# A change to a kernel

A Trainium2 kernel in Tile for eight cores. Each change is traced through the code before it is run; then its result is given, and at the end why.

## The inputs

From the reference program:

~~~python
D_MODEL = 1024
BATCH = 1
SEQ = 256
DEPTH = 2
GRID_W = 64
CTX_LEN = 256
MIX_WIDTH = D_MODEL
M_HEADS = 4
M_DV = MIX_WIDTH // (2 * M_HEADS)
M_DK = M_DV // 2
M_CHUNK = 128
A_HEADS = 8
A_KV_HEADS = 2
A_GROUP = A_HEADS // A_KV_HEADS
A_DH = (MIX_WIDTH - M_HEADS * M_DV) // A_HEADS
Q_BLOCK = 128
ROPE_THETA = 10000.0
D_FF = ((8 * D_MODEL // 3 + 127) // 128) * 128
N_EXPERTS = 8
TOP_K = 2
D_FF_EXPERT = 7 * D_MODEL // 2
EPS = 1e-6
SPLIT_SIZES = (M_HEADS * M_DK, M_HEADS * M_DK, M_HEADS * M_DV, M_HEADS * M_DV, 4 * M_HEADS,
               A_HEADS * A_DH, A_KV_HEADS * A_DH, A_KV_HEADS * A_DH)
D_IN = sum(SPLIT_SIZES)
kernel_name = 'hybrid_mlstm_gqa_moe_dit_prefix'
_drawn_inputs = setup_float32
def setup_float32(seed: int = 0) -> dict:
    key = jax.random.key(0)
    ks = jax.random.split(key, 26)
    D = D_MODEL
    n_dense = (DEPTH + 1) // 2
    n_moe = DEPTH // 2
    def nrm(k, shape, scale):
        return jax.random.normal(k, shape, jnp.float32) * scale
    f_bias = jnp.linspace(3.0, 6.0, M_HEADS, dtype=jnp.float32)
    mlstm_gate_b = jnp.concatenate([
        nrm(ks[8], (DEPTH, M_HEADS), 0.1),
        f_bias + nrm(ks[9], (DEPTH, M_HEADS), 0.1),
        nrm(ks[10], (DEPTH, M_HEADS), 0.1),
        f_bias + nrm(ks[11], (DEPTH, M_HEADS), 0.1)], axis=-1)
    return {
        'x': nrm(ks[0], (BATCH, SEQ, D), 1.0),
        'c': nrm(ks[1], (BATCH, D), 1.0),
        'ctx': nrm(ks[2], (BATCH, CTX_LEN, D), 1.0),
        'c_ctx': nrm(ks[3], (D,), 1.0),
        'ada_w': nrm(ks[4], (DEPTH, D, 6 * D), 0.5 * D ** -0.5),
        'ada_b': nrm(ks[5], (DEPTH, 6 * D), 0.02),
        'norm1_w': 1.0 + nrm(ks[6], (DEPTH, D), 0.02),
        'norm2_w': 1.0 + nrm(ks[7], (DEPTH, D), 0.02),
        'w_in': nrm(ks[12], (DEPTH, D, D_IN), D ** -0.5),
        'mlstm_gate_b': mlstm_gate_b,
        'mlstm_norm_w': 1.0 + nrm(ks[13], (DEPTH, M_HEADS * M_DV), 0.02),
        'q_norm_w': 1.0 + nrm(ks[14], (DEPTH, A_DH), 0.02),
        'k_norm_w': 1.0 + nrm(ks[15], (DEPTH, A_DH), 0.02),
        'w_out': nrm(ks[16], (DEPTH, MIX_WIDTH, D), MIX_WIDTH ** -0.5),
        'ffn_w_gate': nrm(ks[17], (n_dense, D, D_FF), D ** -0.5),
        'ffn_w_up': nrm(ks[18], (n_dense, D, D_FF), D ** -0.5),
        'ffn_w_down': nrm(ks[19], (n_dense, D_FF, D), D_FF ** -0.5),
        'moe_router': nrm(ks[20], (n_moe, D, N_EXPERTS), D ** -0.5),
        'moe_w_gate': nrm(ks[21], (n_moe, N_EXPERTS, D, D_FF_EXPERT), D ** -0.5),
        'moe_w_up': nrm(ks[22], (n_moe, N_EXPERTS, D, D_FF_EXPERT), D ** -0.5),
        'moe_w_down': nrm(ks[23], (n_moe, N_EXPERTS, D_FF_EXPERT, D), D_FF_EXPERT ** -0.5),
        'final_norm_w': 1.0 + nrm(ks[24], (D,), 0.02),
    }
def setup_float32(seed=0):
    import zlib
    import numpy as np
    out = dict(_drawn_inputs(seed))
    spreads = {}
    factors = {'norm1_w': 3.885,
     'norm2_w': 4.067,
     'mlstm_norm_w': 6.29,
     'q_norm_w': 8.0,
     'k_norm_w': 8.0,
     'final_norm_w': 2.856}
    for name, (base, spread) in spreads.items():
        noise = np.random.default_rng([zlib.crc32(name.encode()), seed]).standard_normal(out[name].shape)
        drawn = base * np.exp(spread * noise) if base else spread * noise
        out[name] = jnp.asarray(drawn.astype(out[name].dtype))
    for name, factor in factors.items():
        out[name] = (out[name] * factor).astype(out[name].dtype)
    return out
def setup_inputs():
    return {k: jnp.asarray(v).astype(jnp.bfloat16) for k, v in setup_float32(0).items()}
~~~

## The kernel

This version passes the check below. Parts that the changes do not touch are left out, as marked.

~~~python
from contextlib import ExitStack
import ml_dtypes
import numpy as np
from concourse import mybir
import concourse.bass as bass
BF = mybir.dt.bfloat16
F32 = mybir.dt.float32
F16 = mybir.dt.float16
ALU = mybir.AluOpType
ACT = mybir.ActivationFunctionType
AX = mybir.AxisListType
C = ("core_a", "core_b", "hbm")
GROUPS = [list(range(8))]
# ... lines 14 to 27 left out
def _consts():
# ... lines 29 to 41 left out
    t = np.arange(256)
    row = (t // 64).astype(np.float32)
    col = (t % 64).astype(np.float32)
    inv = (10000.0 ** (-np.arange(16, dtype=np.float32) / 16)).astype(np.float32)
    ang = np.concatenate([row[:, None] * inv, col[:, None] * inv], 1)
    cos, sin = np.cos(ang).astype(np.float32), np.sin(ang).astype(np.float32)
    pc = np.zeros((8, 128, 144), np.float32)
    pair = (np.arange(128) % 64) // 2
    for r in range(8):
        tt = slice(32 * r, 32 * r + 32)
        pc[r, :, 0:32] = cos[tt][:, pair].T
        pc[r, :, 32:64] = 1.0
        pc[r, :, 64:96] = sin[tt][:, pair].T
        h, d = r // 2, r % 2
        pc[r, 64 + d * 8 + h, 140] = 1.0
        pc[r, 64 + d * 8 + 4 + h, 141] = 1.0
        pc[r, 96 + d * 8 + 4 + h, 142] = 1.0
        pc[r, :, 130 + r] = 1.0
        for g in range(16):
            isf = (g // 4) % 2
            pc[r, g, 138] = 1.0 - isf
            pc[r, g, 139] = isf
    c["pc"] = pc
    al = np.zeros((2, 512, 512), bool)
    i = np.arange(256)
    for d in range(2):
        tri = (i[:, None] <= i[None, :]) if d == 0 else (i[:, None] >= i[None, :])
        al[d, :256, :256] = tri
        al[d, 256:, 256:] = tri
        al[d, 256:, :256] = True
    A = al.astype(np.float32)
    st = A.reshape(2, 4, 128, 512).transpose(0, 2, 1, 3).reshape(2, 128, 2048)
# ... lines 74 to 80 stand in the diff
    V, S, G, T = nc.vector, nc.scalar, nc.gpsimd, nc.tensor
    cst = _consts()
    dr = {k: nc.inline_tensor(np.ascontiguousarray(v), name="cst_" + k) for k, v in cst.items()}
    pid = nc.sync.partition_id()
    es = ExitStack()
    with es:
        P1 = es.enter_context(tc.tile_pool(name="persist", bufs=1))
        PS = es.enter_context(tc.tile_pool(name="ps", bufs=7, space=bass.MemoryType.PSUM))
        SL = es.enter_context(tc.tile_pool(name="slots", bufs=8))
        es.enter_context(tc.manual_schedule())
        es2 = ExitStack()
        AP_ = es2.enter_context(tc.tile_pool(name="acts", bufs=1))
        def bank(name):
            return PS.tile([128, 512], F32, name=name, tag="bank")
        def slot(name):
            return SL.tile([128, 6144], BF, name=name, tag="slot")
        def gate(t):
            G.memset(t[0:1, 0:1], 0.0)
        def exchange(parts, after=None, before=None):
            with tc.collective(replica_groups=GROUPS, shared_outs=[p[0] for p in parts], sems=len(parts)) as cc:
                if before is not None:
                    before()
                for j, (d, s_, kw) in enumerate(parts):
                    cc.remote_dma_broadcast_einops(d, s_, remote_sem=cc.sems[j], **kw)
                if after is not None:
                    after()
                for j, (d, s_, kw) in enumerate(parts):
                    cc.wait_inc(cc.sems[j], 16, acquire=[d])
        vc = AP_.tile([16, 128], BF, name="vc")
        vrows = AP_.tile([112, 128], BF, name="vrows")
        vrows2 = AP_.tile([96, 128], BF, name="vrows2")
        xin = AP_.tile([64, 1024], BF, name="xin", tag="hm")
# ... lines 113 to 116 left out
        def rows(t, at, n, ap):
            G.dma_start(out=t[at:at + n, :], in_=ap)
# ... lines 119 to 128 left out
        def load_win(i, ts, which, c0=0, c1=768, k0=0, k1=8):
            w = kp(ins["w_in"][i])
            b = (1552, 0, 768)[which]
            load(kview(ts[which], 768)[:, k0:k1, c0:c1], w[:, k0:k1, b + c0:b + c1])
# ... lines 133 to 146 left out
        S.preload_act_table_set("silu_and_others")
# ... lines 148 to 169 left out
        iotaf = f32c[:, 512:768]
        identb, onesb, ltrib = bfc[:, 0:128], bfc[:, 128:256], bfc[:, 768:896]
        ropeC, ropeS, gsel, eoh = pcs[:, 0:64], pcs[:, 64:128], pcs[64:128, 140:143], pcs[:, 130:138]
# ... lines 173 to 176 left out
        def zero(ps, n=512):
            T.matmul(ps[:, 0:n], lhsT=zr[:, 512:640], rhs=zr[:, 0:n], start=True, stop=True, skip_group_check=True)
        wbank = PS.tile([128, 512], F32, name="wbank", tag="wbank", bufs=1)
        def warm(n):
            for _ in range(n):
                T.matmul(wbank[:], lhsT=wz[:, 0:128], rhs=wz[:], start=True, stop=True)
        vec = P1.tile([128, 96], F32, name="vec")
        vecb = P1.tile([128, 112], F32, name="vecb")
        warm(WARM[0])
        pa0 = bank("pa0")
        zero(pa0, 16)
# ... lines 188 to 198 left out
        def ada_mm3(i, w, n):
# ... lines 200 to 205 left out
            V.tensor_reduce(mine[:], pa[:, 0:6 * n].rearrange("p (m t v) -> p m v t", m=n, t=3), AX.X, ALU.add)
            every = P1.tile([128, 8, n, 2], F32, name=f"every{i}{n}")
            return every[:].rearrange("p r m v -> p (r m) v"), (every[:], mine[:], dict(repeat="R p m v -> S p R m v"))
        def ada_mm(i, pa, w, n):
# ... lines 210 to 217 left out
            return every[:].rearrange("p r m v -> p (r m) v"), (every[:], mine[:], dict(repeat="R p m v -> S p R m v"))
        modt = {}
        def ada_bias(i, md, v0, n):
            V.tensor_tensor(md, md, vecb[:, 48 * i + 8 * v0:48 * i + 8 * v0 + 8 * n].unsqueeze(2).to_broadcast([128, 8 * n, 2]), ALU.add)
            for v in range(n):
                modt[i, v0 + v] = md[:, 8 * v:8 * v + 8, :]
        Acol = {}
        def ada_scale(i, j):
            A1 = P1.tile([128, 8, 2], F32, name=f"A1{i}{j}")
            wv = vecb[:, 96 + 8 * i:104 + 8 * i] if j == 0 else vec[:, 16 + 8 * i:24 + 8 * i]
            V.tensor_scalar_add(A1[:], modt[i, (1, 4)[j]], 1.0)
            V.tensor_tensor(A1[:], A1[:], wv.unsqueeze(2).to_broadcast([128, 8, 2]), ALU.mult)
# ... lines 230 to 233 left out
        warm(WARM[10])
        xt = PS.tile([128, 8, 64], BF, name="xt", tag="bank")
        ss = AP_.tile([64, 1], F32, name="ss")
        S.preload_act_table_set("natural_log_exp_and_others")
        S.activation(AP_.tile([64, 1024], BF, name="sqx", tag="scr")[:], xin[:], ACT.Square, accum_out=ss[:])
# ... lines 239 to 242 left out
        xT = P1.tile([128, 8, 64], F32, name="xT")
        h0 = AP_.tile([128, 8, 64], F32, name="h0", tag="h")
        def before_mods0():
# ... lines 246 to 248 left out
            for at, nm_ in ((60, "q_norm_w"), (62, "k_norm_w")):
                G.dma_start(out=vrows2[at:at + 2, :].rearrange("l (h f) -> l h f", h=2),
                            in_=ins[nm_][:, :].unsqueeze(1).to_broadcast([2, 2, 64]))
            G.dma_start(out=vrows2[80:82, 0:16], in_=ins["mlstm_gate_b"][:, :])
# ... lines 253 to 264 left out
        warm(WARM[1])
        prb = bank("prb")
        T.matmul(prb[:, 0:64], lhsT=ss[:].to_broadcast([64, 128]), rhs=identf[0:64, 0:64], start=True, stop=True)
        warm(WARM[12])
        V.tensor_copy(xT[:], xt[:])
        for k0 in (0, 4):
            ks = slice(k0, k0 + 4)
            V.tensor_tensor(h0[:, ks], xT[:, ks], vecb[:, 96 + k0:100 + k0].unsqueeze(2).to_broadcast([128, 4, 64]), ALU.mult)
            V.tensor_tensor(h0[:, ks], h0[:, ks], prb[:, 0:64].unsqueeze(1).to_broadcast([128, 4, 64]), ALU.mult)
        ada_bias(0, md0, 0, 2)
        G.tensor_copy(f32c[:, 128:768], bfc[:, 128:768])
# ... lines 276 to 278 left out
        def ln(v):
            return v.rearrange("p k (l n) -> p k l n", n=32)
        class Norm:
# ... lines 282 to 291 left out
            def feed(self, k0, k1):
                n = self.n
                S.activation(self.sq[:, k0:k1, 0:n], xT[:, k0:k1, 0:n], ACT.Square)
                for k in range(k0, k1):
                    T.matmul(self.pss[:, 0:n], lhsT=onesf, rhs=self.sq[:, k, 0:n], start=(self.seen == 0), stop=(self.seen == 7))
                    self.seen += 1
                if self.A is not None:
                    self.scale(k0, k1)
            def scale(self, k0, k1):
                n = self.n
                (V if self.sv else G).tensor_tensor(ln(self.h[:, k0:k1, 0:n]), ln(xT[:, k0:k1, 0:n]),
                                self.A[:, k0:k1, 0:n // 32].unsqueeze(3).to_broadcast([128, k1 - k0, n // 32, 32]), ALU.mult)
# ... lines 304 to 310 left out
            def split(self, sh, hl):
# ... lines 312 to 315 left out
                for k0 in range(0, 8, 2):
                    hv = self.h[:, k0:k0 + 2, 0:n]
                    V.tensor_tensor(hv, hv, r[:, 0:n].unsqueeze(1).to_broadcast([128, 2, n]), ALU.mult)
                    V.tensor_tensor(ln(hv), ln(hv), sh[:, k0:k0 + 2, 0:n // 32].unsqueeze(3).to_broadcast([128, 2, n // 32, 32]), ALU.add)
                    S.activation(hl[:, k0:k0 + 2, 0, 0:n], hv, ACT.Copy)
# ... lines 321 to 323 left out
        class Norm0:
            def split(self, sh, hl):
                sc = modt[0, 1]
                def lo(k0):
                    V.tensor_tensor(hl[:, k0:k0 + 2, 1, :].bitcast(F16), h0[:, k0:k0 + 2, :], hl[:, k0:k0 + 2, 0, :], ALU.subtract)
                for k0 in range(0, 8, 2):
                    hv = h0[:, k0:k0 + 2, :]
                    V.scalar_tensor_tensor(ln(hv), sc[:, k0:k0 + 2, :].unsqueeze(3).to_broadcast([128, 2, 2, 32]), 1.0, ln(hv),
                                           ALU.add, ALU.mult)
                    V.tensor_tensor(ln(hv), ln(hv), sh[:, k0:k0 + 2, :].unsqueeze(3).to_broadcast([128, 2, 2, 32]), ALU.add)
                    S.activation(hl[:, k0:k0 + 2, 0, :], hv, ACT.Copy)
# ... lines 335 to 338 left out
        G.memset(kz[:], 0.0)
        def mixer(i, need_ctx, nrm, win, wo, win_after, post):
            hl = AP_.tile([128, 8, 2, 64], BF, name="hl", tag="hl")
            nrm.split(modt[i, 0], hl)
            Wc, Wa, Wb = (kview(t, 768) for t in win)
            def wcol(c0, w):
                if c0 >= 1552:
                    return Wc[:, :, c0 - 1552:c0 - 1552 + w]
                if c0 >= 1536:
                    return wgt[:, :, 0:w]
                return Wa[:, :, c0:c0 + w] if c0 < 768 else Wb[:, :, c0 - 768:c0 - 768 + w]
            def proj(ps, sl, c0, w):
                W_ = wcol(c0, w)
                for k in range(8):
                    for t in range(2):
                        T.matmul(ps[0:w, sl * 64:sl * 64 + 64], lhsT=W_[:, k], rhs=term(t, hl[:, k, t, :]),
                                 start=(k == 0 and t == 0), stop=(k == 7 and t == 1))
            send = AP_.tile([128, 8, 4, 64], F32, name="send", tag="big2")
            G.memset(send[64:128, :, 3, :], 0.0)
            pB = bank("pB")
            zero(pB)
            cols = [(1552 + s * 128, 128) for s in range(6)] + [(1536, 16)]
            for k in range(8):
                for sl, (c0, w) in enumerate(cols):
                    for t in range(2):
                        T.matmul(pB[0:w, sl * 64:sl * 64 + 64], lhsT=wcol(c0, w)[:, k], rhs=term(t, hl[:, k, t, :]),
                                 start=False, stop=(k == 7 and t == 1), skip_group_check=True)
            if i == 0:
                for j in range(3):
                    V.tensor_copy(s3[:, :, j, :], silv)
                    if j < 2:
                        V.tensor_tensor(silv, silv, s3[:, :, j, :], ALU.subtract)
                vt = PS.tile([128, 96], BF, name="vt", tag="bank")
# ... lines 372 to 402 stand in the diff
            V.tensor_scalar(gm[:], gm[:], pcs[0:16, 139:140], None, ALU.mult)
# ... lines 404 to 413 stand in the diff
                V.tensor_tensor(ov, qk[sl_, 0:4, :], qr[sl_, 0:4, :], ALU.mult)
                V.tensor_tensor(send[64:128, 4 * p:4 * p + 4, 1, :], qk[sl_, 4:5, :].to_broadcast([64, 4, 64]),
                                qr[sl_, 4:5, :].to_broadcast([64, 4, 64]), ALU.mult)
# ... lines 417 to 426 stand in the diff
                G.tensor_copy(send[96:112, :, 3, :], gh[:].unsqueeze(1).to_broadcast([16, 8, 64]))
            exchange([(rec[:], send[:].rearrange("p s b (l n) -> p s b l n", l=2),
                       dict(rearrange="R p S b l n -> S p b l R n"))],
                     after=win_after, before=send_gates)
            sg = AP_.tile([128, 4, 64], F32, name="sg")
            def outgate():
                pC = bank("pC")
                for s in range(4):
                    proj(pC, s, 1024 + s * 128, 128)
                return pC
            def outgate2(pC):
                V.tensor_scalar(sg[:], pC[:, 0:256].rearrange("p (s n) -> p s n", s=4), -80.0, -1.0, ALU.max, ALU.mult)
                S.activation(sg[:], sg[:], ACT.Exp)
                S.activation(sg[:], sg[:], ACT.Ln, bias=1.0)
                S.activation(sg[:], sg[:], ACT.Exp, scale=-1.0)
                V.tensor_tensor(sg[:], vec[:, 40 + 4 * i:44 + 4 * i].unsqueeze(2).to_broadcast([128, 4, 64]), sg[:], ALU.mult)
            if i == 1:
                pC = outgate()
            warm(WARM[2 + 4 * i])
            if i == 1:
                outgate2(pC)
            rv = rec[:].rearrange("p b l r n -> p b l (r n)")
            nt = 4 if need_ctx else 2
            tbs = range(nt)
            def sbs_of(tb):
                return (0, 1, 2, 3) if tb < 2 else (2, 3)
            def tok(p0, p1, blk, tb):
                return rv[p0:p1, blk, tb // 2, 128 * (tb % 2):128 * (tb % 2) + 128]
            kzv = kz[:].rearrange("p j (l n) -> p j l n", l=2)
            V.tensor_copy(kzv[64:128, 1], rv[64:128, 1])
            S.activation(kzv[0:64, 0], rv[0:64, 1], ACT.Copy)
# ... lines 458 to 473 left out
            def att_max(tb):
                V.tensor_reduce(nm[:, tb:tb + 1], pSs[tb][:, (0 if tb < 2 else 256):512], AX.X, ALU.max, negate=True)
# ... lines 476 to 483 left out
            V.tensor_reduce(Bc[:], pbv, AX.X, ALU.add)
# ... lines 485 to 488 left out
            for tb in range(4):
                T.matmul(pu[:, tb * 128:(tb + 1) * 128], lhsT=uc[:, tb:tb + 1].to_broadcast([128, 128]), rhs=identf,
                         start=True, stop=True)
            att_max(0)
            if need_ctx:
# ... lines 494 to 497 left out
            for tb in tbs:
                a, b = (0, 512) if tb < 2 else (256, 512)
                V.tensor_tensor_reduce(scr[:, a:b], pu[:, a:b], M_ts[:, tb, a:b], 1.0, 0.0, ALU.add, ALU.max,
                                       Mc[:, tb:tb + 1])
            Mn = AP_.tile([128, 4], BF, name="Mn")
            V.tensor_scalar(Mn[:, 0:nt], Mc[:, 0:nt], -1.0, None, ALU.mult)
# ... lines 504 to 507 left out
            G.memset(vm[:, :, 128:129], 1.0)
            G.memset(va[:, :, 64:128], 1.0)
# ... lines 510 to 512 left out
            S.activation(vm[:, :, 0:128], pvm[:].rearrange("p (t n) -> p t n", t=4), ACT.Copy)
# ... lines 514 to 516 left out
            S.activation(va[:, :, 0:64], pva[:, 0:256].rearrange("p (t n) -> p t n", t=4), ACT.Copy)
            Pa = AP_.tile([128, 4, 512], F32, name="Pa", tag="Pa")
            def att_exp(sb):
                n = 256 if (sb < 2 or not need_ctx) else 512
                pS = bank("pS")
                T.matmul(pS[:, 0:n], lhsT=kz[:, 1, sb * 128:(sb + 1) * 128], rhs=rv[:, 0, 0:n // 256], start=True, stop=True)
                for tb in range(n // 128):
                    T.matmul(pS[:, tb * 128:(tb + 1) * 128], lhsT=nm[:, tb:tb + 1].to_broadcast([128, 128]), rhs=identb,
# ... lines 525 to 527 left out
            def lstm_exp(sb):
                n = 256 if (sb < 2 or not need_ctx) else 512
# ... lines 530 to 533 left out
                for tb in range(n // 128):
                    T.matmul(pm[:, tb * 128:(tb + 1) * 128], lhsT=Mn[:, tb:tb + 1].to_broadcast([128, 128]), rhs=identb,
                             start=False, stop=True, skip_group_check=True)
                S.activation(Pm[:, sb, 0:n], pm[:, 0:n], ACT.Exp, bias=uc[:, sb:sb + 1])
                V.tensor_tensor(Pm[:, sb, 0:n], Pm[:, sb, 0:n], psm[:, 0:n], ALU.mult)
# ... lines 539 to 546 left out
            G.memset(s2[:, :, 1, :], 0.0)
            hm = AP_.tile([128, 4, 128], F32, name="hm", tag="hm")
            dn = AP_.tile([128, 4], F32, name="dn")
            def lstm_out(half):
# ... lines 551 to 559 left out
                V.scalar_tensor_tensor(d2, pov[:, :, 128], -1.0, d2, ALU.mult, ALU.max)
                V.reciprocal(d2, d2)
                V.tensor_tensor(hm[:, 2 * half:2 * half + 2, :], pov[:, :, 0:128],
                                d2.unsqueeze(2).to_broadcast([128, 2, 128]), ALU.mult)
            rla = AP_.tile([64, 512], F32, name="rla", tag="scr")
            pO = bank("pO")
            def att_out():
                for sb in (2, 3, 0, 1):
                    n = 256 if (sb < 2 or not need_ctx) else 512
# ... lines 569 to 571 left out
            if need_ctx:
# ... lines 573 to 575 left out
            for l in range(nt // 2):
                V.tensor_tensor(s2[0:64, :, 1, 32 * l:32 * l + 32], pO[0:64, 256 * l:256 * l + 256].rearrange("p (r n) -> p r n", r=8),
                                rla[:, 256 * l:256 * l + 256].rearrange("p (r n) -> p r n", r=8), ALU.mult)
# ... lines 579 to 581 left out
            for l in range(nt // 2):
                S.activation(s2[:, :, 0, 32 * l:32 * l + 32],
                             pt[:, 256 * l:256 * l + 256].rearrange("p (r n) -> p r n", r=8), ACT.Copy)
            if i == 0:
                mdB, partB = ada_mm3(0, adaB, 4)
            if not need_ctx:
                G.memset(s2[:, :, 0, 32:64], 0.0)
            r2 = AP_.tile([128, 8, 2, 64], F32, name="r2", tag="r2")
            if i == 0:
                pC = outgate()
                outgate2(pC)
                mod1.append(ada_mm3(1, kview(ada1, 768), 6))
            warm(WARM[3 + 4 * i])
            exchange([(r2[:], s2[:], dict(rearrange="R p S b n -> S p R b n"))] + ([partB] if i == 0 else []), after=post.after)
            n = 64 if need_ctx else 32
# ... lines 597 to 599 left out
            V.tensor_tensor(ym[:, :, 0:n], r2v[:, :, 0, 0, 0:n], r2v[:, :, 1, 0, 0:n], ALU.add)
# ... lines 601 to 605 left out
            warm(WARM[13])
            for p in range(2):
                av = r2v[0:64, :, p, 1, 0:n]
                sl_ = slice(64 * p, 64 * p + 64)
                V.tensor_copy(yl[sl_, 4:8, 0, 0:n], av)
                if p == 0:
                    V.tensor_tensor(yl[sl_, 4:8, 1, 0:n].bitcast(F16), av, yl[sl_, 4:8, 0, 0:n], ALU.subtract)
                else:
                    ya = AP_.tile([64, 4, 64], BF, name="ya")
                    V.tensor_copy(ya[:, :, 0:n], av)
                    V.tensor_tensor(yl[sl_, 4:8, 1, 0:n].bitcast(F16), av, ya[:, :, 0:n], ALU.subtract)
            V.tensor_tensor(ym[:, :, 0:n], ym[:, :, 0:n], sg[:, :, 0:n], ALU.mult)
            rstd(sqm[:, :, 0:n], pzv, 128)
            V.tensor_tensor(ym[:, :, 0:n], ym[:, :, 0:n], sqm[:, :, 0:n], ALU.mult)
            V.tensor_copy(yl[:, 0:4, 0, 0:n], ym[:, :, 0:n])
            V.tensor_tensor(yl[:, 0:4, 1, 0:n].bitcast(F16), ym[:, :, 0:n], yl[:, 0:4, 0, 0:n], ALU.subtract)
            if i == 0:
                ada_bias(0, mdB, 2, 4)
                ada_scale(0, 1)
            pw = [bank("pw0"), bank("pw1")]
            for t in pw:
                zero(t, 256)
            WOv = kview(wo, 768)
            for ks in ((4, 8), (0, 4)):
                for m in range(8):
                    Wm = WOv[:, :, m * 128:(m + 1) * 128] if m < 6 else wor[:, :, (m - 6) * 128:(m - 5) * 128]
                    for k in range(*ks):
                        for t in range(2):
                            T.matmul(pw[m // 4][:, (m % 4) * 64:(m % 4) * 64 + n], lhsT=Wm[:, k], rhs=term(t, yl[:, k, t, 0:n]),
                                     start=False, stop=(k == 3 and t == 1), skip_group_check=True)
            pwv = [t[:, 0:256].rearrange("p (m n) -> p m n", m=4) for t in pw]
            tmp = AP_.tile([128, 8, 64], F32, name="tmp")
            for m0, m1 in ((0, 4), (4, 6), (6, 8)):
                ms = slice(m0, m1)
# ... lines 640 to 646 stand in the diff
        wo0, go_wo0 = load_wo(0)
        wgu = slot("wgu")
        wdn = slot("wdn")
        ffx = slot("ffx")
        ada1 = slot("ada1")
        WG, WU = (wgu[:, 2816 * j:2816 * j + 2816].rearrange("p (k f) -> p k f", k=8) for j in range(2))
        WD = wdn[:, 0:3072].rearrange("p (m f) -> p m f", m=3)
        ft = ((0, 128), (128, 256), (256, 352))
        def after_e1():
            gate(win0[2][:, 256:768])
            load_win(0, win0, 2, 256, 768)
            load_ada(0, adaB, 2048, 512)
            go_wo0()
            load(WG, kp(ins["ffn_w_gate"][0]))
            load(WU, kp(ins["ffn_w_up"][0]))
            for m, (a, b) in enumerate(ft):
                load(WD[0:b - a, m, :], ins["ffn_w_down"][0, a:b, :])
            load_ada(1, kview(ada1, 768), 0, 768)
            load(rt[:], ins["moe_router"][0].rearrange("(k p) e -> p k e", p=128))
        n2 = {}
        mod1 = []
        def feed2(a, b):
            if a == 0:
                n2[0] = Norm(AP_, 64, Acol[0, 1])
            n2[0].feed(a, b)
        mixer(0, True, Norm0(), win0, wo0, after_e1, Post(None, feed2))
        win1 = slots_win(1)
        wo1, go_wo1 = load_wo(1)
        hl = AP_.tile([128, 8, 2, 64], BF, name="hl", tag="hl")
        n2[0].split(modt[0, 3], hl)
        S.preload_act_table_set("silu_and_others")
        warm(WARM[4])
# ... lines 679 to 682 left out
            for j in range(3):
                load_win(1, win1, j)
            load_wgt(1)
            go_wo1()
        md1, part1 = mod1[0]
        exchange([(HA[j], hl[:, 2 * j:2 * j + 2], dict(repeat="R p k t n -> S p R k t n")) for j in range(4)] + [part1],
                 after=after_h)
        aT = AP_.tile([128, 3, 2, 512], BF, name="aT", tag="Pa")
        for m, (a, b) in enumerate(ft):
            w = b - a
            pgt = bank("pgt")
            pup = bank("pup")
            for kh in range(4):
                for (ps, W_) in ((pgt, WG), (pup, WU)):
                    for k in range(2):
                        for t in range(2):
                            T.matmul(ps[0:w, :], lhsT=W_[:, 2 * kh + k, a:b], rhs=term(t, HA[kh][:, :, k, t, :]),
                                     start=(kh == 0 and k == 0 and t == 0), stop=(kh == 3 and k == 1 and t == 1),
                                     skip_group_check=True)
            fe = AP_.tile([128, 512], F32, name="fe", tag="fe", bufs=2)
            S.activation(fe[0:w, :], pgt[0:w, :], ACT.Silu)
            V.tensor_tensor(fe[0:w, :], fe[0:w, :], pup[0:w, :], ALU.mult)
            S.activation(aT[0:w, m, 0, :], fe[0:w, :], ACT.Copy)
            V.tensor_tensor(aT[0:w, m, 1, :].bitcast(F16), fe[0:w, :], aT[0:w, m, 0, :], ALU.subtract)
            if m == 1:
                ada_bias(1, md1, 0, 6)
                ada_scale(1, 0)
                ada_scale(1, 1)
        S.preload_act_table_set("natural_log_exp_and_others")
        f4 = lambda ap: ap.rearrange("p (s m n) -> p s m n", s=8, m=2)
        ffv = ffx[:].bitcast(F32)
# ... lines 714 to 720 stand in the diff
                pds[m] = bank("pd")
            for kk in kks:
                a, b = ft[kk]
                for t in range(2):
                    T.matmul(pds[m][:], lhsT=WD[0:b - a, kk, m * 128:(m + 1) * 128], rhs=term(t, aT[0:b - a, kk, t, :]),
                             start=(kk == 0 and t == 0), stop=(kk == 2 and t == 1), skip_group_check=True)
        for m in range(3):
            down(m, (0, 1))
        nrm1 = Norm(AP_, 64, Acol[1, 0])
        moe_slots = [slot(f"moe{j}") for j in range(4)]
        def load_moe(j, t):
            f0 = 256 * j
            load(t[:, 0:2048].rearrange("p (k f) -> p k f", k=8), kp(ins["moe_w_gate"][0, 0])[:, :, f0:f0 + 256])
            load(t[:, 2048:4096].rearrange("p (k f) -> p k f", k=8), kp(ins["moe_w_up"][0, 0])[:, :, f0:f0 + 256])
            load(t[:, 4096:6144].rearrange("p (j f) -> p j f", j=2),
                 ins["moe_w_down"][0, 0, f0:f0 + 256, :].rearrange("(j p) f -> p j f", p=128))
        def after_p3():
            gate(moe_slots[0])
# ... lines 739 to 772 stand in the diff
            for j in range(4, 6):
                t = slot(f"moe{j}")
                moe_slots.append(t)
                load_moe(j, t)
        n2b = {}
        def after_e2b():
            for j in range(6, 8):
                t = slot(f"moe{j}")
                moe_slots.append(t)
                if j == 6:
                    gate(t)
                load_moe(j, t)
        MP = {}
        def feed4(a, b):
            if a == 0:
                n2b[0] = Norm(P1, 32, Acol[1, 1])
            n2b[0].feed(a, b)
        mixer(1, False, nrm1, win1, wo1, after_e1b, Post(after_e2b, feed4))
        es2.close()
        SB = es.enter_context(tc.tile_pool(name="slotsb", bufs=5))
# ... lines 793 to 799 stand in the diff
                T.matmul(plg[0:32, 0:8], lhsT=term(t, hl[:, k, t, 0:32]), rhs=rt[:, k, :], start=(k == 0 and t == 0), stop=(k == 7 and t == 1))
        ptk = PS.tile([128, 1024], BF, name="ptk", tag="bank")
# ... lines 802 to 809 stand in the diff
        V.max(top[:], lg[:])
# ... lines 811 to 816 stand in the diff
        wf = MA.tile([32, 8], F32, name="wf")
        w2 = MA.tile([32, 8], F32, name="w2")
        V.tensor_scalar(w2[:], lg[:], top[:, 1:2], gt[:, 1:2], ALU.is_equal, ALU.mult)
        V.tensor_scalar(wf[:], lg[:], top[:, 0:1], gt[:, 0:1], ALU.is_equal, ALU.mult)
        V.tensor_tensor(wf[:], wf[:], w2[:], ALU.add)
        S.preload_act_table_set("silu_and_others")
        hall = MA.tile([128, 2, 1024], BF, name="hall", tag="t4a")
        wall = MA.tile([128, 2, 8], F32, name="wall")
        def after_pay():
            for j in range(8, NG):
                t = SB.tile([128, 6144], BF, name=f"moeb{j}", tag="slotb") if j < 13 else slot(f"moe{j}")
                moe_slots.append(t)
                if j == 8:
                    gate(t)
                load_moe(j, t)
        exchange([(hall[:], pay[:], dict(repeat="R (a b) f -> S (R b) a f", sizes={"a": 2})),
                  (wall[:], wf[:], dict(repeat="R (a b) f -> S (R b) a f", sizes={"a": 2}))], after=after_pay)
# ... lines 834 to 842 stand in the diff
        V.tensor_reduce(wsf[:], wx[:], AX.X, ALU.add)
        mk = MA.tile([128, 2], BF, name="mk")
        V.tensor_scalar(mk[:], wsf[:], 0.0, None, ALU.is_gt)
        T.matmul(pp[:, 0:1], lhsT=ltrib, rhs=mk[:, 0:1], start=True, stop=True)
        T.matmul(pp[:, 1:2], lhsT=onesb, rhs=mk[:, 0:1], start=True, stop=False)
        T.matmul(pp[:, 1:2], lhsT=ltrib, rhs=mk[:, 1:2], start=False, stop=True)
        T.matmul(pp[:, 2:3], lhsT=onesb, rhs=mk[:, 0:1], start=True, stop=False)
        T.matmul(pp[:, 2:3], lhsT=onesb, rhs=mk[:, 1:2], start=False, stop=True)
        cnt = MA.tile([128, 1], mybir.dt.int32, name="cnt")
        V.tensor_scalar(cnt[:], pp[:, 2:3], 1.0, None, ALU.max)
        pos = MA.tile([128, 2], F32, name="pos")
# ... lines 854 to 860 stand in the diff
        ne = nc.tensor.value_load(cnt[0:1, 0:1], min_val=1, max_val=256)
        sr = T.shape_register(0)
        T.move_shape([sr], [[(1, ne)]])
        def mm(o, lhsT, rhs, start, stop):
# ... lines 865 to 872 stand in the diff
            ov = Xe[:, 2 * q:2 * q + 2, :].rearrange("p k n -> p (k n)")
            if q % 2:
                V.tensor_copy(ov, px[:])
            else:
                S.activation(ov, px[:], ACT.Copy)
        pgu = pgu + [wbank]
        SelT = MA.tile([128, 2, 2, 128], BF, name="SelT")
        gsl = MA.tile([128, 2], F32, name="gsl")
        NTT = 2 * NG
        aes = {}
        def gateup(f):
            t = moe_slots[f // 2]
            j = f % 2
            ps = pgu[f % 3]
            for u in range(2):
                W_ = t[:, 2048 * u:2048 * u + 2048].rearrange("p (k f) -> p k f", k=8)
                for k in range(8):
                    mm(ps[:, 256 * u:256 * u + 256], W_[:, k, j * 128:(j + 1) * 128], Xe[:, k, :], k == 0, k == 7)
            fe = MA.tile([128, 256], F32, name="fem", tag="fem", bufs=3)
            S.activation(fe[:], ps[:, 0:256], ACT.Silu)
            ae = MA.tile([128, 256], BF, name="ae", tag="ae", bufs=4)
            V.tensor_tensor(ae[:], fe[:], ps[:, 256:512], ALU.mult)
            aes[f] = ae
        def downp(f):
            W_ = moe_slots[f // 2][:, 4096:6144].rearrange("p (j f) -> p j f", j=2)[:, f % 2]
            for m in range(8):
                mm(py[m // 2][:, (m % 2) * 256:(m % 2) * 256 + 256], W_[:, m * 128:(m + 1) * 128], aes[f][:], False, f == NTT - 1)
        for f in range(NTT):
            gateup(f)
            if f >= 2:
                downp(f - 2)
            if f == NTT - 1:
                pst = PS.tile([128, 1024], BF, name="pst", tag="bank")
                for hf in range(2):
                    for a in range(2):
                        T.transpose(pst[:, (2 * hf + a) * 128:(2 * hf + a + 1) * 128], Sel[:, a, hf * 128:(hf + 1) * 128], identb)
                S.activation(SelT[:].rearrange("p h a n -> p (h a n)"), pst[:, 0:512], ACT.Copy)
                pgs = bank("pgs")
                for hf in range(2):
                    for a in range(2):
                        T.matmul(pgs[:, 2 * hf:2 * hf + 2], lhsT=Sel[:, a, hf * 128:(hf + 1) * 128], rhs=wsp[:, a, :], start=(a == 0), stop=(a == 1))
                V.tensor_reduce(gsl[:], pgs[:, 0:4].rearrange("p (h t) -> p h t", h=2), AX.X, ALU.add)
# ... lines 915 to 920 left out
        E = (lambda o, i_, sc=None: S.activation(o, i_, ACT.Copy) if sc is None else S.activation(o, i_, ACT.Copy, scale=sc),
             lambda o, i_, sc=None: V.tensor_copy(o, i_) if sc is None else V.tensor_scalar(o, i_, sc, None, ALU.mult))
        def st1(q):
            E[q % 2](yT[:, 2 * q:2 * q + 2, :].rearrange("p k n -> p (k n)"), py[q][:])
# ... lines 925 to 931 left out
        def st3(q):
# ... lines 933 to 937 left out
            for j in range(2):
                m = q * 2 + j
                ov = acc4[:, m // 4, :, m % 4, :].rearrange("p s (a b) -> p a s b", a=2)
                E[j](ov, pc_[:, j * 256:(j + 1) * 256].rearrange("p (a s b) -> p a s b", a=2, s=8))
# ... lines 942 to 953 left out
        S.preload_act_table_set("natural_log_exp_and_others")
        warm(WARM[9])
        exchange([(r4[j][:], acc4[:, j], dict(rearrange="R p S m n -> S p R m n")) for j in range(2)])
# ... lines 957 to 960 left out
        for k0 in (0, 4):
            ks = slice(k0, k0 + 4)
# ... lines 963 to 965 left out
            V.tensor_tensor(fin[:, ks], pr4[:, 0:128].rearrange("p (m n) -> p m n", m=4),
                            modt[1, 5][:, k0:k0 + 4, 0:1].to_broadcast([128, 4, 32]), ALU.mult)
            V.tensor_tensor(xT[:, ks, 0:32], xT[:, ks, 0:32], fin[:, ks], ALU.add)
            S.activation(sqf[:, ks], xT[:, ks, 0:32], ACT.Square)
            V.tensor_tensor(fin[:, ks], xT[:, ks, 0:32], vec[:, 32 + k0:36 + k0].unsqueeze(2).to_broadcast([128, 4, 32]), ALU.mult)
# ... lines 971 to 978 left out
        S.activation(fsb[0][:], pf[0][0:32, :], ACT.Copy, scale=rf[:, 0:1])
        V.tensor_scalar(fsb[1][:], pf[1][0:32, :], rf[:, 0:1], None, ALU.mult)
        oall = [MA.tile([128, 2, 512], BF, name=f"oall{j}", tag=("t4b", "t4c")[j]) for j in range(2)]
        exchange([(oall[j][:], fsb[j][:], dict(repeat="R (a b) f -> S (R b) a f", sizes={"a": 2})) for j in range(2)])
        ov = out[0].rearrange("(r a b) (j d) -> j a r b d", r=8, a=2, j=2)
        for j in range(2):
            for a in range(2):
                (nc.sync if a else nc.scalar).dma_start(out=ov[j, a], in_=oall[j][:, a, :])
~~~

## The check

Each version is built for the chip and then run in the instruction-level simulator with its race detector on. The run must end, and the outputs must be finite and agree with the reference within bounds. A version can fail by a data race, a semaphore race, a deadlock, NaN or inf, wrong values, a read of memory that it has not written, or a refusal by the build. The simulator fills memory that was never written with NaN and refuses most reads of bytes that still belong to an earlier tile. Tile gives a tile its slot at its first write; tiles of one tag take their slots in the order in which the code first writes them, while other ready work may be reordered; a deadlock over slots is found when the kernel is built.

## Change 1, to the kernel above

~~~diff
--- before.py
+++ after.py
@@ -74,7 +74,7 @@
     ts = A.transpose(0, 2, 1).reshape(2, 4, 128, 512).transpose(0, 2, 1, 3).reshape(2, 128, 2048)
     c["A"] = np.concatenate([st, (1 - st) * NEG, (1 - ts) * NEG], 2).astype(bf)
     return c
-WARM = (6, 5, 16, 3, 16, 3, 14, 12, 3, 6, 4, 3, 10, 4)
+WARM = (6, 5, 16, 3, 16, 3, 14, 12, 14, 6, 4, 5, 10, 4, 7, 1, 6, 4)
 def kernel(tc, ins, outs):
     nc = tc.nc
     out = outs[0]
@@ -372,31 +372,32 @@
                 T.transpose(vt[:], vrows2[:], identb[0:96, 0:96])
                 V.tensor_copy(vec[:, 16:82], vt[:, 16:82])
             pBv = pB[:].rearrange("p (s n) -> p s n", s=8)
-            pA = bank("pA")
-            for s in range(4):
-                proj(pA, s, s * 128, 128)
-            pAv = pA[:].rearrange("p (s n) -> p s n", s=8)
+            pA = [bank("pA0"), bank("pA1")]
+            pAv = [t[:, 0:256].rearrange("p (s n) -> p s n", s=4) for t in pA]
             qk = AP_.tile([128, 5, 64], F32, name="qk")
             qs = AP_.tile([128, 5, 64], F32, name="qs")
             qr = AP_.tile([128, 5, 64], F32, name="qr")
             S.activation(qs[:], pBv[:, 0:5, :], ACT.Square)
             V.tensor_scalar(qk[:, 0:4, :], pBv[:, 0:4, :], vec[:, 60 + i:61 + i], 0.125, ALU.mult, ALU.mult)
             V.tensor_scalar(qk[:, 4:5, :], pBv[:, 4:5, :], vec[:, 62 + i:63 + i], None, ALU.mult)
+            for s in (0, 1):
+                proj(pA[0], s, s * 128, 128)
             pq = bank("pq")
             T.matmul(pq[:, 0:320], lhsT=blkf, rhs=qs[:], start=True, stop=True)
             pr = bank("pr")
             T.matmul(pr[:, 0:320], lhsT=swapf, rhs=qk[:], start=True, stop=True)
-            for s in range(4, 8):
-                proj(pA, s, s * 128, 128)
+            for s in range(2, 8):
+                proj(pA[s // 4], s % 4, s * 128, 128)
             g0 = AP_.tile([16, 64], F32, name="g0")
             V.tensor_scalar(g0[:], pBv[0:16, 6, :], vec[0:16, 80 + i:81 + i], None, ALU.add)
             ga = AP_.tile([16, 64], F32, name="ga")
             V.scalar_tensor_tensor(ga[:], g0[:], -1.0, g0[:], ALU.mult, ALU.max)
+            for kv in range(2):
+                S.activation(send[0:64, 4 * kv:4 * kv + 4, 3, :],
+                             pBv[64 * kv:64 * kv + 64, 5:6, :].to_broadcast([64, 4, 64]), ACT.Copy)
             S.activation(ga[:], ga[:], ACT.Exp, scale=-1.0)
             S.activation(ga[:], ga[:], ACT.Ln, bias=1.0)
             rstd(qr[:], pq[:, 0:320].rearrange("p (s n) -> p s n", s=5), 64)
-            V.tensor_tensor(qs[:], pr[:, 0:320].rearrange("p (s n) -> p s n", s=5),
-                            ropeS.unsqueeze(1).to_broadcast([128, 5, 64]), ALU.mult)
             V.tensor_tensor(qk[:], qk[:], ropeC.unsqueeze(1).to_broadcast([128, 5, 64]), ALU.mult)
             gm = AP_.tile([16, 64], F32, name="gm")
             V.scalar_tensor_tensor(gm[:], g0[:], 0.0, ga[:], ALU.min, ALU.subtract)
@@ -404,10 +405,9 @@
             V.scalar_tensor_tensor(gm[:], g0[:], pcs[0:16, 138:139], gm[:], ALU.mult, ALU.add)
             gh = AP_.tile([16, 64], BF, name="gh")
             V.tensor_copy(gh[:], gm[:])
+            V.tensor_tensor(qs[:], pr[:, 0:320].rearrange("p (s n) -> p s n", s=5),
+                            ropeS.unsqueeze(1).to_broadcast([128, 5, 64]), ALU.mult)
             V.tensor_tensor(qk[:], qk[:], qs[:], ALU.add)
-            for kv in range(2):
-                S.activation(send[0:64, 4 * kv:4 * kv + 4, 3, :],
-                             pBv[64 * kv:64 * kv + 64, 5:6, :].to_broadcast([64, 4, 64]), ACT.Copy)
             for p in range(2):
                 ov = send[64:128, :, 0, :].rearrange("p (c2 q) n -> p c2 q n", q=2)[:, :, p, :]
                 sl_ = slice(64 * p, 64 * p + 64)
@@ -417,10 +417,11 @@
             for p in range(2):
                 for j, (blk, sc) in enumerate(((0, 0.125), (1, 1.0))):
                     ov = send[0:64, :, blk, :].rearrange("p (t hp d) n -> p t hp d n", t=2, hp=2)[:, :, p]
-                    S.activation(ov, pAv[64 * p:64 * p + 64, 2 * j:2 * j + 2, :].unsqueeze(2).to_broadcast([64, 2, 2, 64]),
+                    S.activation(ov, pAv[0][64 * p:64 * p + 64, 2 * j:2 * j + 2, :].unsqueeze(2).to_broadcast([64, 2, 2, 64]),
                                  ACT.Copy, scale=sc)
             ov = send[:, :, 2, :].rearrange("p (h d) n -> p h d n", d=2)
-            S.activation(ov, pAv[:, 4:8, :].unsqueeze(2).to_broadcast([128, 4, 2, 64]), ACT.Copy)
+            S.activation(ov[:, 0:2], pAv[1][:, 0:2, :].unsqueeze(2).to_broadcast([128, 2, 2, 64]), ACT.Copy)
+            V.tensor_copy(ov[:, 2:4], pAv[1][:, 2:4, :].unsqueeze(2).to_broadcast([128, 2, 2, 64]))
             rec = AP_.tile([128, 4, 2, 8, 32], F32, name="rec", tag="big1")
             def send_gates():
                 G.tensor_copy(send[64:80, :, 3, :], gm[:].unsqueeze(1).to_broadcast([16, 8, 64]))
@@ -640,7 +641,11 @@
                 V.tensor_tensor(ln(tmp[:, ms, 0:n]), ln(pwv[m0 // 4][:, m0 % 4:m0 % 4 + m1 - m0, 0:n]),
                                 modt[i, 2][:, ms, 0:n // 32].unsqueeze(3).to_broadcast([128, m1 - m0, n // 32, 32]), ALU.mult)
                 V.tensor_tensor(xT[:, ms, 0:n], xT[:, ms, 0:n], tmp[:, ms, 0:n], ALU.add)
+                if not need_ctx:
+                    warm(WARM[15])
                 post.feed(m0, m1)
+            if not need_ctx:
+                warm(WARM[16])
         class Post:
             def __init__(self, after, feed):
                 self.after, self.feed = after, feed
@@ -714,7 +719,10 @@
         s3t = [AP_.tile([128, 8, 2, 64], F32, name=f"s3t{q}", tag=("s2", "r2")[q])[:] for q in range(2)]
         s3t += [f4(ffv[:, 1024 * q:1024 * q + 1024]) for q in range(2)]
         r3t = [AP_.tile([128, 8, 2, 64], F32, name=f"r3t{q}", tag=("Pm", "big1", "vmt")[q])[:] for q in range(3)]
-        r3t.append(f4(ffv[:, 2048:3072]))
+        fm = lambda ap: ap.rearrange("p (m s n) -> p m s n", s=8, m=2)
+        s3t[3], r3l = fm(ffv[:, 1024:2048]), fm(ffv[:, 2048:3072])
+        pieces = [(2 * q, 2 * q + 2, s3t[q], r3t[q]) for q in range(3)]
+        pieces += [(6 + j, 7 + j, s3t[3][:, j].unsqueeze(2), r3l[:, j].unsqueeze(2)) for j in range(2)]
         pds = {}
         def down(m, kks):
             if m not in pds:
@@ -739,34 +747,37 @@
             for j in (3, 0, 1):
                 load_moe(j, moe_slots[j])
         acc = AP_.tile([128, 8, 64], F32, name="acc")
-        for q in range(4):
-            for m in (2 * q, 2 * q + 1):
+        for m0, m1, sp, _ in pieces:
+            for m in range(m0, m1):
                 down(m, (2,) if m < 3 else (0, 1, 2))
                 pv = pds[m][:].rearrange("p (r n) -> p r n", r=8)
-                S.activation(s3t[q][:, :, m % 2, :], pv, ACT.Copy)
-        with tc.collective(replica_groups=GROUPS, shared_outs=list(r3t), sems=4) as cc:
+                S.activation(sp[:, :, m - m0, :], pv, ACT.Copy)
+        with tc.collective(replica_groups=GROUPS, shared_outs=[p[3] for p in pieces], sems=5) as cc:
             def snd(q):
-                cc.remote_dma_broadcast_einops(r3t[q], s3t[q], remote_sem=cc.sems[q], rearrange="R p S m n -> S p R m n")
+                cc.remote_dma_broadcast_einops(pieces[q][3], pieces[q][2], remote_sem=cc.sems[q], rearrange="R p S m n -> S p R m n")
             def rcv(q):
-                cc.wait_inc(cc.sems[q], 16, acquire=[r3t[q]])
+                cc.wait_inc(cc.sems[q], 16, acquire=[pieces[q][3]])
             snd(0)
             snd(1)
             rcv(0)
             snd(2)
             rcv(1)
             snd(3)
+            rcv(2)
+            snd(4)
             after_p3()
-            rcv(2)
             rcv(3)
+            rcv(4)
         nrm1.sv = True
-        for q in range(4):
+        for q, (k0, k1, _, rp) in enumerate(pieces):
             warm(WARM[5] if q < 3 else WARM[11])
-            k0 = 2 * q
-            V.tensor_reduce(acc[:, k0:k0 + 2, :], r3t[q].rearrange("p r m n -> p m n r"), AX.X, ALU.add)
-            V.tensor_tensor(ln(acc[:, k0:k0 + 2, :]), ln(acc[:, k0:k0 + 2, :]),
-                            modt[0, 5][:, k0:k0 + 2, :].unsqueeze(3).to_broadcast([128, 2, 2, 32]), ALU.mult)
-            V.tensor_tensor(xT[:, k0:k0 + 2, :], xT[:, k0:k0 + 2, :], acc[:, k0:k0 + 2, :], ALU.add)
-            nrm1.feed(k0, k0 + 2)
+            ks = slice(k0, k1)
+            V.tensor_reduce(acc[:, ks, :], rp.rearrange("p r m n -> p m n r"), AX.X, ALU.add)
+            V.tensor_tensor(ln(acc[:, ks, :]), ln(acc[:, ks, :]),
+                            modt[0, 5][:, ks, :].unsqueeze(3).to_broadcast([128, k1 - k0, 2, 32]), ALU.mult)
+            V.tensor_tensor(xT[:, ks, :], xT[:, ks, :], acc[:, ks, :], ALU.add)
+            nrm1.feed(k0, k1)
+        warm(WARM[14])
         def after_e1b():
             gate(moe_slots[2])
             load_moe(2, moe_slots[2])
@@ -793,7 +804,6 @@
         MA = es.enter_context(tc.tile_pool(name="moe", bufs=1))
         hl = MA.tile([128, 8, 2, 64], BF, name="hlm", tag="hlm")
         n2b[0].split(modt[1, 3][:, :, 0:1], hl)
-        S.preload_act_table_set("natural_log_exp_and_others")
         plg = bank("plg")
         for k in range(8):
             for t in range(2):
@@ -802,8 +812,7 @@
         for k in range(8):
             T.transpose(ptk[0:32, k * 128:(k + 1) * 128], hl[:, k, 0, 0:32], identb)
         pay = MA.tile([32, 1024], BF, name="pay", tag="t2a")
-        for j in range(2):
-            S.activation(pay[:, 512 * j:512 * j + 512], ptk[0:32, 512 * j:512 * j + 512], ACT.Copy)
+        warm(WARM[17])
         lg = MA.tile([32, 8], F32, name="lg")
         V.tensor_copy(lg[:], plg[0:32, 0:8])
         top = MA.tile([32, 8], F32, name="top")
@@ -811,6 +820,8 @@
         gt = MA.tile([32, 2], F32, name="gt")
         V.tensor_tensor(gt[:, 0:1], top[:, 1:2], top[:, 0:1], ALU.subtract)
         S.activation(gt[:, 1:2], gt[:, 0:1], ACT.Exp)
+        S.activation(pay[:, 0:512], ptk[0:32, 0:512], ACT.Copy)
+        V.tensor_copy(pay[:, 512:1024], ptk[0:32, 512:1024])
         V.tensor_scalar_add(gt[:, 0:1], gt[:, 1:2], 1.0)
         V.reciprocal(gt[:, 0:1], gt[:, 0:1])
         V.tensor_tensor(gt[:, 1:2], gt[:, 1:2], gt[:, 0:1], ALU.mult)
@@ -834,9 +845,11 @@
         pp = bank("pp")
         pgu = [bank(f"pgu{j}") for j in range(2)]
         py = [bank(f"py{j}") for j in range(4)]
-        for t in pgu + py + [wbank]:
+        for t in py:
             zero(t)
         warm(WARM[8])
+        for t in pgu + [wbank]:
+            zero(t)
         wx = MA.tile([128, 2, 8], F32, name="wx")
         V.tensor_tensor(wx[:], wall[:], eoh.unsqueeze(1).to_broadcast([128, 2, 8]), ALU.mult)
         wsf = MA.tile([128, 2], F32, name="wsf")
@@ -854,7 +867,7 @@
         V.scalar_tensor_tensor(pos[:], pp[:, 0:2], 1.0, mk[:], ALU.add, ALU.mult)
         Sel = MA.tile([128, 2, 256], BF, name="Sel")
         for a in range(2):
-            (V, G)[a].tensor_scalar(Sel[:, a, :], iotaf, pos[:, a:a + 1], None, ALU.is_equal)
+            V.tensor_scalar(Sel[:, a, :], iotaf, pos[:, a:a + 1], None, ALU.is_equal)
         wsp = MA.tile([128, 2, 2], BF, name="wsp")
         V.tensor_copy(wsp[:, :, 0], wsf[:])
         V.tensor_tensor(wsp[:, :, 1], wsf[:], wsp[:, :, 0], ALU.subtract)
@@ -865,8 +878,10 @@
             T.matmul(o.shape_from_register(sr), lhsT=lhsT, rhs=rhs.shape_from_register(sr), start=start, stop=stop,
                      skip_group_check=True)
         Xe = MA.tile([128, 8, 256], BF, name="Xe", tag="t4b")
+        pxs = pgu + [wbank, bank("px3")]
+        zero(pxs[3])
         for q in range(4):
-            px = (pgu + [wbank])[q % 3]
+            px = pxs[q]
             for k in (2 * q, 2 * q + 1):
                 for a in range(2):
                     mm(px[:, (k % 2) * 256:(k % 2) * 256 + 256], hall[:, a, k * 128:(k + 1) * 128], Sel[:, a, :], a == 0, a == 1)
~~~

### Trace

**Step 1. The hunks.**
- `WARM`: 14 entries become 18; entries 8 and 11 change.
- Mixer: `pA` becomes two PSUM tiles of tag "bank". Projections 2 and 3 move after `pq`/`pr`. The v copies into `send` block 3 and the `qs` rope product move. The block-2 copy is split between ScalarE and VectorE.
- Mixer end: `warm(WARM[15])` and `warm(WARM[16])` for `need_ctx` False.
- FFN collective: `pieces`, five sends, five semaphores, a new layout for the last two thirds of `ffv`.
- Reduction: five pieces, plus `warm(WARM[14])`.
- MoE head: one preload removed; the `pay` copies move and split.
- `zero` of `pgu` and `wbank` goes after the warm-up; both `Sel` halves go on VectorE; a new bank `px3`.

**Step 2. WARM.** The largest index used is 17 and the tuple has 18 entries. `warm` writes only `wbank`, from `wz`. Does anything expect `wbank` contents across a new call? Its first reader is the `px` evacuation. In the new text `zero(wbank)` follows `warm(WARM[8])`, and no `warm` stands between that and `px`.

**Step 3. pA banks.** How many "bank" tiles live at once? For i=0: `pB`, `vt`, `pA0`, `pq`, `pr`, `pA1`, that is 6 of 7, and `vt` ends at the copy to `vec`. `pA1` is first written after `pr`, in code order, so its being named earlier does not matter. For i=1 `vt` is absent. Whatever `nrm.split` holds stands partly in left-out lines, but its statistic bank ends before `hl` exists. The evacuations of all these banks precede the exchange in code order, so later tiles find free banks.

**Step 4. pA indices.** `for s in (0, 1)` fills `pA[0]` slots 0 and 1. `for s in range(2, 8)`: s=2 gives `pA[0]` slot 2; s=3 slot 3; s=4 `pA[1]` slot 0; s=7 `pA[1]` slot 3. Each group starts with `start=True`, which clears the bank's written bits. The Trainium skill's PSUM page says that only bits are cleared, not data, and each group is complete before the next one starts in that bank. Slots 0 and 1 therefore keep their sums while 2 and 3 accumulate. The readers: `pAv[0][..., 2*j:2*j+2]` takes 0,1 then 2,3; `pAv[1]` 0..3 is the old 4..7. Each is a [.,4,64] view of 256 columns. The indices agree.

**Step 5. The split block-2 copy.** ScalarE writes `ov[:, 0:2]` and VectorE `ov[:, 2:4]`, disjoint heads of shape [128,2,2,64]. Both read bank `pA1`: could they collide? Two engines reading one bank and quadrant is a hardware error, but these are accesses to one tile, and Tile orders any same-bank pair of two engines within a tensor. The same rule covers ScalarE's slot-5 read of `pB` beside the VectorE reads of `pB`.

**Step 6. Moved lines.** Does the later `qs` write still see the right inputs? `pq` reads the squared `qs` earlier in the code; the overwrite follows as a tracked write after read. `pr` reads `qk` before the `ropeC` product, as its matmul stands above. `qk[:] + qs[:]` comes straight after the new `qs`. `gm` and `gh` do not touch `qs`. The v copy writes `send[0:64, ..., 3, :]`, away from the memset on partitions 64 to 127, and reads `pB` slot 5, finished before. All closed.

**Step 7. FFN layouts.** `fm` makes [128, 2, 8, 64] from 1024 floats. `s3t[3]` is `ffv` 1024:2048, `r3l` is 2048:3072, and `s3t[2]` is 0:1024: disjoint within 3072 floats. Piece 3 is (6, 7, `s3t[3][:, 0].unsqueeze(2)`, …) with shape [128,8,1,64]; piece 4 uses index 1. Production: q=0 takes m=0,1; q=2 takes m=4,5; q=3 takes m=6; q=4 takes m=7. `sp[:, :, m - m0, :]` has last index 0 for both single pieces and is [128,8,64], equal to `pv`. Every byte of each source is written before its send. No printed line uses `r3t[3]` any longer.

**Step 8. Five sends.** The order is snd 0, 1, rcv 0, snd 2, rcv 1, snd 3, rcv 2, snd 4, `after_p3`, rcv 3, rcv 4. Can a wait hold back what a peer needs? rcv 2 needs the peers' snd 2, which every core issues before its own rcv 2, and of data snd 4 needs only its source. Rcv 3 and 4 follow snd 4. No cycle of waits forms. Each send has its own semaphore, counted to 16 once, and five semaphores are also what the `HA` exchange takes. The moved rcv 2 only delays the `after_p3` loads, and nothing before rcv 4 waits on those loads.

**Step 9. Reduction.** First trip: `ks` 0:2, as before. Trip q=3: `ks` 6:7, `rp` rearranged to [128,1,64,8], reduced into [128,1,64]; the modulation broadcast is [128,1,2,32]. Trip q=4: 7:8. `nrm1.feed(6, 7)` issues one matmul with seen=6, and `feed(7, 8)` one with seen=7, which sets `stop`. The total is eight. The new warms write another bank than `pss`.

**Step 10. MoE head.** Does removing the preload leave Exp or Ln without a table? "natural_log_exp_and_others" was preloaded before the FFN reduction, and the printed mixer calls are Exp, Ln, Copy and Square. The skill's ScalarE page also says a compiler pass loads a table before each activation that needs one. `ptk` is one bank of bf16, read by ScalarE then VectorE under the same-tile order of step 5; bf16 reads of PSUM are legal at element alignment. Both halves of `pay` are written before the exchange.

**Step 11. px3 and the seven banks.** Live of tag "bank": `pp`, `pgu0`, `pgu1`, `py0`..`py3`, seven of seven. `px3` is an eighth: does it hang? Its first write is `zero(pxs[3])`. The last printed readers of `pp` are `cnt` and `pos`, both on VectorE, above and independent of that zero. Slots come from a free pool, so `px3` takes the bank of `pp`. `px3` ends with its q=3 copy, leaving a bank for `pst`; `pgs` can take the bank of `pgu1`, whose last `gateup` is done by then. A `pp` use in left-out lines cannot be seen.

**Step 12. Contents of the px banks.** `mm` writes only `ne` columns of each half, while the copy reads `px[:]` whole. `pgu0`, `pgu1`, `wbank` and `px3` are each zeroed over 512 columns first, so the tail is finite and zero. Later `gateup` overwrites with `start=True` on the same `ne` columns. `py` is zeroed before the warm-up and accumulates with `start=False`; nothing restarts those banks. `zero(px3)` has a static shape and does not use `sr`.

**Step 13. Sel.** The a=1 half on VectorE has the same operands as a=0: fp32 `iotaf`, fp32 `pos` column, bf16 output in SBUF. Legal.

**Step 14. Weighing.** No fault was met. The riskiest new access is `zero(pxs[3])`, an eighth bank of seven; `V.scalar_tensor_tensor(pos[:], pp[:, 0:2], ...)` closes it as the last printed reader of `pp`. What remains is the builder's handling of two shared outputs in one tile. The forecast is a pass.

Verdict before the run: it passes the check (chance of passing: 85 in 100).

### Result

The version passed the check.

## Why change 1 passed

A near version read memory that it had not written, or went out of bounds:

~~~text
concourse.bass_interp.WorkerFailure: Worker process crashed during simulation: 1 (exit code 1), 2 (exit code 1), 3 (exit code 1), 4 (exit code 1), 5 (exit code 1), 6 (exit code 1), 7 (exit code 1), 8 (exit code 1)
Worker 1 raised RuntimeError: Attempt to read data for psum tensor px3_2447 (id: 101) accessed memory that's potentially conflicting with
- pd_1411 (line 94, id: 59)
- pO_2036 (line 94, id: 85)
- ptk_2320 (line 811, 
~~~

From that version to this one:

~~~diff
--- before.py
+++ after.py
@@ -880,4 +880,5 @@
         Xe = MA.tile([128, 8, 256], BF, name="Xe", tag="t4b")
         pxs = pgu + [wbank, bank("px3")]
+        zero(pxs[3])
         for q in range(4):
             px = pxs[q]
~~~

The easiest place to break was the fourth `px` bank. `mm` sizes the moving operand and output with `shape_from_register(sr)`, so it writes only `ne` columns of each 256-column half, with `ne` between 1 and 256. The copy into `Xe` then reads `px[:]` whole, all 512 columns.

Three of the banks in `pxs` are zeroed by `for t in pgu + [wbank]`. `bank("px3")` is new and gets its slot at its first write. In the near version that write was the partial `mm`, so the bank's remaining columns still belonged to earlier tiles. The message says so: reading `px3_2447` "accessed memory that's potentially conflicting with" `pd_1411`, `pO_2036` and `ptk_2320`, all PSUM tiles of tag "bank" (its list is cut off). The one added line, `zero(pxs[3])`, writes all 512 columns (`zero` has `n=512`), so every byte that the copy reads is this tile's own. The check's stated rule decides: most reads of bytes that still belong to an earlier tile are refused, and this copy's was.

The kernel before the change was protected because it used only `pgu + [wbank]`, each zeroed first. The printed readers of `Xe` go through `mm` and so use `ne` columns.

On a chip. No chip run of this version is shown, and a pass in the simulator leaves that open.

The trace in hindsight. Step 12 decided it: it set "`mm` writes only `ne` columns of each half" against "the copy reads `px[:]` whole" and closed it with the zeroing of `px3`, the line the near version lacked. Step 14 ranked the same line as riskiest, but for its slot.

Step 8 is false in "The moved rcv 2 only delays the `after_p3` loads": `wait_inc` by default executes nothing and holds no engine, and no `after_p3` load accesses the acquired buffer, so it delays no load.

Steps 3 and 11 rested partly on left-out lines. The pass settles, for the simulator and build, the slots of `px3` and the two shared outputs in one tile, both left open.

To carry over. When a change adds a PSUM tile written through a register-held shape and read whole, check that a full-width write of that new tile comes before the read, as for its siblings.
